# A change to a kernel

A Trainium2 kernel in Tile. Each change is traced through the code before it is run; then its result is given, and at the end why.

## The inputs

From the reference program:

~~~python
D_MODEL = 1024
BATCH = 1
SEQ = 1024
DEPTH = 2
GRID_W = 64
CTX_LEN = 256
N_MIXERS = 2
EPS = 1e-6
CHUNK = 128
A_WIDTH = 2 * D_MODEL
A_GROUPS = 8
A_GROUP_DIM = A_WIDTH // A_GROUPS
HEAD_DIM = 64
N_HEADS = D_MODEL // HEAD_DIM
N_KV_HEADS = 4
Q_PER_KV = N_HEADS // N_KV_HEADS
WINDOW = 128
BLOCK = 128
ROPE_THETA = 10000.0
N_FREQ = HEAD_DIM // 4
QKV_DIM = (N_HEADS + 2 * N_KV_HEADS) * HEAD_DIM
FFN_DIM = 2816
CONV_W = 3
N_LAYERS_A = (DEPTH + 1) // 2
N_LAYERS_B = DEPTH // 2
kernel_name = "hybrid_gmlp_swa_convglu_dit"
_drawn_inputs = setup_inputs
def setup_inputs(seed: int = 0) -> dict:
    key = jax.random.key(seed)
    ks = jax.random.split(key, 24)
    n = lambda k, shape: jax.random.normal(k, shape, jnp.float32)
    D, E, F = D_MODEL, A_WIDTH, FFN_DIM
    return {
        "x": n(ks[0], (BATCH, SEQ, D)),
        "c": n(ks[1], (BATCH, D)),
        "ctx": n(ks[2], (BATCH, CTX_LEN, D)),
        "c_ctx": n(ks[3], (D,)),
        "ada_w": n(ks[4], (DEPTH, D, 6 * D)) * (0.5 * D ** -0.5),
        "ada_b": n(ks[5], (DEPTH, 6 * D)) * 0.01,
        "norm_g": 1.0 + 0.05 * n(ks[6], (DEPTH, 4, D)),
        "a_w_in": n(ks[7], (N_LAYERS_A, D, 2 * E)) * D ** -0.5,
        "a_ln_g": 1.0 + 0.05 * n(ks[8], (N_LAYERS_A, E)),
        "a_ln_b": 0.02 * n(ks[9], (N_LAYERS_A, E)),
        "a_w_s": n(ks[10], (N_LAYERS_A, A_GROUPS, CHUNK, CHUNK)) * CHUNK ** -0.5,
        "a_b_s": 1.0 + 0.05 * n(ks[11], (N_LAYERS_A, A_GROUPS, CHUNK)),
        "a_w_out": n(ks[12], (N_LAYERS_A, E, D)) * E ** -0.5,
        "b_w_qkv": n(ks[13], (N_LAYERS_B, D, QKV_DIM)) * D ** -0.5,
        "b_b_qkv": 0.02 * n(ks[14], (N_LAYERS_B, QKV_DIM)),
        "b_sink": n(ks[15], (N_LAYERS_B, N_HEADS)),
        "b_w_o": n(ks[16], (N_LAYERS_B, N_HEADS * HEAD_DIM, D)) * (N_HEADS * HEAD_DIM) ** -0.5,
        "f_w_up": n(ks[17], (DEPTH, D, 2 * F)) * D ** -0.5,
        "f_conv_w": n(ks[18], (DEPTH, CONV_W, F)) * CONV_W ** -0.5,
        "f_conv_b": 0.02 * n(ks[19], (DEPTH, F)),
        "f_w_down": n(ks[20], (DEPTH, F, D)) * F ** -0.5,
    }
def setup_inputs(seed=0):
    import zlib
    import numpy as np
    out = dict(_drawn_inputs(seed))
    spreads = {}
    factors = {'a_ln_g': 5.141, 'a_ln_b': 8.0, 'a_b_s': 5.321, 'b_sink': 8.0, 'f_conv_b': 7.998}
    for name, (base, spread) in spreads.items():
        noise = np.random.default_rng([zlib.crc32(name.encode()), seed]).standard_normal(out[name].shape)
        drawn = base * np.exp(spread * noise) if base else spread * noise
        out[name] = __import__('jax').numpy.asarray(drawn.astype(out[name].dtype))
    for name, factor in factors.items():
        out[name] = (out[name] * factor).astype(out[name].dtype)
    return out
~~~

## The kernel

This version passes the check below.

~~~python
from contextlib import ExitStack
import numpy as np
import concourse.bass as bass
import concourse.tile as tile
from concourse import mybir
from concourse.masks import make_identity
from concourse._compat import with_exitstack
F32 = mybir.dt.float32
F32R = mybir.dt.float32r
AF = mybir.ActivationFunctionType
ALU = mybir.AluOpType
P = 128
D = 1024
KD = D // P
SEQ = 1024
CTX = 256
E = 2048
FFN = 2816
NF = FFN // P
EPS = 1e-6
BIG = 1.0e30
HD = 64
NH = 16
NKV = 4
FB = 4
@with_exitstack
def hybrid_kernel(
    ctx: ExitStack,
    tc: tile.TileContext,
    x_in, c_in, ctx_in, cctx_in, ada_w, ada_b, norm_g, w_in, ln_g, ln_b, w_s, b_s,
    w_out, w_qkv, b_qkv, sink_in, w_o, w_up, conv_w, conv_b, w_down, rope, out,
):
    nc = tc.nc
    V, S, G, T = nc.vector, nc.scalar, nc.gpsimd, nc.tensor
    const = ctx.enter_context(tc.tile_pool(name="const", bufs=1))
    sb = ctx.enter_context(tc.tile_pool(name="sb", bufs=1))
    ps = ctx.enter_context(tc.tile_pool(name="ps", bufs=1, space=bass.MemoryType.PSUM))
    dr = ctx.enter_context(tc.tile_pool(name="dr", bufs=1, space=bass.MemoryType.DRAM))
    uid = [0]
    def nm(s):
        uid[0] += 1
        return f"{s}_{uid[0]}"
    def t_raw():
        return sb.tile([P, 1024], F32, name=nm("raw"), tag="raw", bufs=3)
    def t_row(dt=F32, shape=(P, 1024)):
        return sb.tile(list(shape), dt, name=nm("row"), tag="row", bufs=7)
    def t_tmp(shape=(P, 648), dt=F32):
        return sb.tile(list(shape), dt, name=nm("tmp"), tag="tmp", bufs=8)
    def t_big(shape, dt=F32R):
        return sb.tile(list(shape), dt, name=nm("big"), tag="big", bufs=2)
    def t_act(shape=(P, 2, 644), dt=F32R):
        return sb.tile(list(shape), dt, name=nm("act"), tag="act", bufs=6)
    def t_y(shape=(P, 5, 1024), dt=F32):
        return sb.tile(list(shape), dt, name=nm("y"), tag="y", bufs=1)
    def t_acc():
        return sb.tile([P, 1024], F32, name=nm("acc"), tag="acc", bufs=2)
    def t_gate():
        return sb.tile([P, 1024], F32, name=nm("gate"), tag="gate", bufs=2)
    def t_sm(w=2):
        return sb.tile([P, w], F32, name=nm("sm"), tag="sm", bufs=24)
    def t_w(tag, dt=F32R, shape=(P, 1024)):
        return sb.tile(list(shape), dt, name=nm(tag), tag=tag, bufs=4)
    def psA(shape=(P, 2, 512)):
        return ps.tile(list(shape), F32, name=nm("psA"), tag="psA", bufs=2)
    def psB(shape=(P, 512)):
        return ps.tile(list(shape), F32, name=nm("psB"), tag="psB", bufs=4)
    def wsplit(dview, a):
        raw = t_raw()
        nc.sync.dma_start(raw.rearrange("p (a b) -> p a b", a=a), dview)
        hi, lo = t_w("wh"), t_w("wl")
        S.copy(hi, raw)
        V.tensor_sub(lo, raw, hi)
        return hi.rearrange("p (a b) -> p a b", a=a), lo.rearrange("p (a b) -> p a b", a=a)
    def w_cols(w, col):
        return wsplit(w[:, col:col + P].rearrange("(k p) n -> p k n", p=P), KD)
    def w_rows(w, row, col):
        return wsplit(w[row:row + 2 * P, col:col + 512].rearrange("(k p) n -> p k n", p=P), 2)
    def mm3(p, wh, wl, xh, xl, first, last):
        T.matmul(p, wh, xh, start=first, stop=False)
        T.matmul(p, wh, xl, start=False, stop=False)
        T.matmul(p, wl, xh, start=False, stop=last)
    vec = lambda v: v.rearrange("(k p) -> k p", p=P)
    def load_rows(dviews):
        R = sum(v.shape[0] for v in dviews)
        rows = t_tmp((P, P))
        o = 0
        for v in dviews:
            nc.sync.dma_start(rows[o:o + v.shape[0], :], v)
            o += v.shape[0]
        return rows, R
    def cols_of(rows, R, name):
        p = psB((P, P))
        T.transpose(out=p[:, :R], in_=rows[:R, :], identity=ident[:R, :R])
        cols = const.tile([P, R], F32, name=name)
        V.tensor_copy(cols, p[:, :R])
        return cols
    ident = const.tile([P, P], F32, name="ident")
    make_identity(nc, ident)
    ones = const.tile([P, P], F32, name="ones")
    G.memset(ones, 1.0)
    mhalf = const.tile([P, 1], F32, name="mhalf")
    G.memset(mhalf, -0.5)
    mone = const.tile([P, 2], F32, name="mone")
    G.memset(mone, -1.0)
    rstT = const.tile([P, 96], F32, name="rstT")
    modc = const.tile([P, 8, 2, 8], F32, name="modc")
    crows, cR = load_rows([vec(c_in[0]), vec(cctx_in)])
    adab, aR = load_rows([ada_b.rearrange("l (k p) -> (l k) p", p=P)])
    ngr, nR = load_rows([norm_g.rearrange("l i (k p) -> (l i k) p", p=P)])
    S.activation(crows[:cR, :], crows[:cR, :], AF.Silu)
    ccols = cols_of(crows, cR, "ccols")
    abcols = cols_of(adab, aR, "abcols")
    ngcols = cols_of(ngr, nR, "ngcols")
    slots = {}
    def mod_cols(l, m, s):
        if (l, m) not in slots:
            slots[(l, m)] = len(slots)
        return modc[:, slots[(l, m)], s, :]
    def finish_cols(l, m, s, p, ks):
        dst = mod_cols(l, m, s)[:, ks]
        V.tensor_tensor(out=dst, in0=p, in1=abcols[:, 48 * l + 8 * m:48 * l + 8 * m + 8][:, ks], op=ALU.add)
        if m in (1, 4):
            o = 32 * l + (0 if m == 1 else 16)
            V.scalar_tensor_tensor(out=dst, in0=dst, scalar=1.0, in1=ngcols[:, o:o + 8][:, ks],
                                   op0=ALU.add, op1=ALU.mult)
    def ada_steps(l, m, streams):
        accs = [t_acc() for _ in streams]
        for k in range(KD):
            raw = t_raw()
            nc.sync.dma_start(raw, ada_w[l, k * P:(k + 1) * P, m * D:(m + 1) * D])
            for s, acc in zip(streams, accs):
                cc = ccols[:, 8 * s + k:8 * s + k + 1]
                if k == 0:
                    V.tensor_scalar(out=acc, in0=raw, scalar1=cc, scalar2=None, op0=ALU.mult)
                else:
                    V.scalar_tensor_tensor(out=acc, in0=raw, scalar=cc, in1=acc, op0=ALU.mult, op1=ALU.add)
            yield
        if m in (2, 5):
            bb, ng = t_row(), t_row()
            nc.sync.dma_start(bb, ada_b[l, m * D:(m + 1) * D].partition_broadcast(P))
            nc.sync.dma_start(ng, norm_g[l, 1 if m == 2 else 3].partition_broadcast(P))
            for s, acc in zip(streams, accs):
                g = t_gate()
                for h in range(2):
                    hs = slice(h * 512, (h + 1) * 512)
                    p = psB()
                    T.matmul(p, ones, acc[:, hs], start=True, stop=True)
                    V.tensor_tensor(out=g[:, hs], in0=p, in1=bb[:, hs], op=ALU.add)
                V.tensor_tensor(out=g, in0=g, in1=ng, op=ALU.mult)
                gates[(l, m, s)] = g
        else:
            for s, acc in zip(streams, accs):
                p = psB()
                for k in range(KD):
                    T.matmul(p[:, k:k + 1], acc[:, k * P:(k + 1) * P], ones[:, 0:1], start=True, stop=True)
                finish_cols(l, m, s, p[:, 0:KD], slice(0, KD))
        yield
    gates = {}
    def chain(*gens):
        for g in gens:
            yield from g
    def step(gen, n=1):
        for _ in range(n):
            next(gen, None)
    xs = [None] + [dr.tile([10 * P, D], F32, name=f"xs{i}") for i in range(1, 4)]
    xT = [dr.tile([P, KD, 10 * P], F32, name=f"xT{i}") for i in range(4)]
    vscr = [dr.tile([5 * P, E], F32, name=f"vscr{i}") for i in range(2)]
    qscr = dr.tile([SEQ, 2 * D], F32, name="qscr")
    oscr = dr.tile([P, KD, 2, SEQ], F32, name="oscr")
    woscr = dr.tile([2, KD, P, 2, 512], F32, name="woscr")
    def src_row(stage, t):
        if stage == 0:
            return x_in[0, t * P:(t + 1) * P, :] if t < 8 else ctx_in[0, (t - 8) * P:(t - 7) * P, :]
        return xs[stage][t * P:(t + 1) * P, :]
    nrst = [0]
    def rstd_of(src):
        junk = t_tmp((P, 1024), mybir.dt.bfloat16)
        r = rstT[:, nrst[0]:nrst[0] + 1]
        nrst[0] += 1
        ss = t_sm(1)
        S.activation(junk, src, AF.Square, accum_out=ss)
        G.tensor_scalar(out=ss, in0=ss, scalar1=1.0 / D, scalar2=EPS, op0=ALU.mult, op1=ALU.add)
        G.tensor_tensor(out=r, in0=ss, in1=mhalf, op=ALU.pow)
        return r
    def normed(src, dst):
        r = rstd_of(src)
        G.tensor_scalar(out=dst, in0=src, scalar1=r, scalar2=0.0, op0=ALU.mult, op1=ALU.add)
    def flip(stage, t, xn):
        xt = t_row(shape=(P, KD, P))
        for q in range(2):
            p = psB((P, 4, P))
            for k in range(4):
                kk = 4 * q + k
                T.transpose(out=p[:, k, :], in_=xn[:, kk * P:(kk + 1) * P], identity=ident)
            S.copy(xt[:, 4 * q:4 * q + 4, :], p)
        S.dma_start(xT[stage][:, :, t * P:(t + 1) * P], xt)
        return xt
    def build(stage, l, mi, segs, zeros, W):
        hh, hl = t_big((P, KD, 648)), t_big((P, KD, 648))
        for k in range(KD):
            tm = t_tmp()
            for a, b in zeros:
                G.memset(tm[:, a:b], 0.0)
            for col, tok, n in segs:
                nc.sync.dma_start(tm[:, col:col + n], xT[stage][:, k, tok:tok + n])
            for col, tok, n in segs:
                s = 0 if tok < SEQ else 1
                V.tensor_scalar(out=tm[:, col:col + n], in0=tm[:, col:col + n],
                                scalar1=mod_cols(l, mi + 1, s)[:, k:k + 1], scalar2=mod_cols(l, mi, s)[:, k:k + 1],
                                op0=ALU.mult, op1=ALU.add)
            S.copy(hh[:, k, 0:W], tm[:, 0:W])
            V.tensor_sub(hl[:, k, 0:W], tm[:, 0:W], hh[:, k, 0:W])
        return hh, hl
    def halo(hb, xt, l, mi, c, col):
        tm = t_sm(KD)
        V.tensor_tensor(out=tm, in0=xt[:, :, c], in1=mod_cols(l, mi + 1, 0), op=ALU.mult)
        V.tensor_tensor(out=tm, in0=tm, in1=mod_cols(l, mi, 0), op=ALU.add)
        V.tensor_copy(hb[0][:, :, col], tm)
        V.tensor_sub(hb[1][:, :, col], tm, hb[0][:, :, col])
    def up_cols(p, w, hh, hl, c0, hw):
        wh, wl = w
        for k in range(KD):
            for i, (a, b) in enumerate(((wh, hh), (wh, hl), (wl, hh))):
                for h in range(2):
                    T.matmul(p[:, h, :hw], a[:, k, :], b[:, k, c0 + h * hw:c0 + (h + 1) * hw],
                             start=(k == 0 and i == 0), stop=(k == KD - 1 and i == 2))
    def wo_steps():
        for k in range(KD):
            raw = t_raw()
            nc.sync.dma_start(raw, w_o[0, k * P:(k + 1) * P, :])
            hi, lo = t_w("wh"), t_w("wl")
            S.copy(hi, raw)
            V.tensor_sub(lo, raw, hi)
            for z, (w, eng) in enumerate(((hi, S), (lo, G))):
                eng.dma_start(woscr[:, k, :, z, :].rearrange("h p n -> p h n"),
                              w.bitcast(F32).rearrange("p (h n) -> p h n", h=2))
            yield
    def post_norm(stage, t, y, gate, final=False, inplace=False):
        xr = t_row()
        nc.sync.dma_start(xr, src_row(stage, t))
        r = rstd_of(y)
        V.scalar_tensor_tensor(out=y, in0=y, scalar=r, in1=gate, op0=ALU.mult, op1=ALU.mult)
        V.tensor_tensor(out=xr, in0=xr, in1=y, op=ALU.add)
        if final:
            nc.sync.dma_start(out[0, t * P:(t + 1) * P, :], xr)
            return None
        xn = y if inplace else t_row()
        normed(xr, xn)
        S.dma_start(xs[stage + 1][t * P:(t + 1) * P, :], xr)
        return xn
    def down_group(w, f0, nf, acts, joff, y, first, order, last=None):
        units = {}
        def get(h, u):
            if (h, u) not in units:
                n = min(2, nf - 2 * u)
                units[(h, u)] = w_rows(w, (f0 + 2 * u) * P, h * 512)
            return units[(h, u)]
        def one(h, i):
            p = psB()
            j = joff[i]
            for f in range(nf):
                wh, wl = get(h, f // 2)
                ah, al = acts[f // 2]
                mm3(p, ah[:, f % 2, j:j + P], al[:, f % 2, j:j + P], wh[:, f % 2, :], wl[:, f % 2, :],
                    f == 0, f == nf - 1)
            yv = y[:, i, h * 512:(h + 1) * 512]
            if first:
                S.copy(yv, p)
            else:
                V.tensor_tensor(out=yv, in0=p, in1=yv, op=ALU.add)
        if last is None:
            for h in range(2):
                for i in order:
                    one(h, i)
        else:
            for n, i in enumerate(order):
                for h in range(2):
                    one(h, i)
                last(n, i)
    later = []
    def flushes():
        while later:
            later.pop(0)()
            yield
    def flush():
        for fn in later:
            fn()
        later.clear()
    def finisher(stage, tiles, y, gate, order, final, on_flip=None):
        xn = {}
        def do_flip(i):
            xt = flip(stage + 1, tiles[i], xn[i])
            if on_flip:
                on_flip(tiles[i], xt)
        def last(n, i):
            xn[i] = post_norm(stage, tiles[i], y[:, i, :], gate(tiles[i]), final)
            if final:
                return
            if n >= 2:
                do_flip(order[n - 2])
            if n == len(order) - 1:
                for m in order[-2:]:
                    later.append(lambda m=m: do_flip(m))
        return last
    LAT, MIX = [0, 1, 2, 3, 4], [5, 6, 7, 8, 9]
    hh0, hl0 = t_big((P, KD, 648)), t_big((P, KD, 648))
    xn0 = t_y()
    for i, t in enumerate(LAT):
        nc.sync.dma_start(xn0[:, i, :], src_row(0, t))
        normed(xn0[:, i, :], xn0[:, i, :])
    for qd in range(4):
        acc = t_acc()
        av = acc[:, 0:512].rearrange("p (s n) -> p s n", s=2)
        for kq in range(4):
            rv = t_act((P, 2, 2, 256), F32)
            for s in range(2):
                nc.sync.dma_start(
                    rv[:, :, s, :],
                    ada_w[0, kq * 256:(kq + 1) * 256, s * D + qd * 256:s * D + (qd + 1) * 256]
                    .rearrange("(k p) n -> p k n", p=P))
            for k in range(2):
                kk = 2 * kq + k
                cc = ccols[:, kk:kk + 1]
                if kk == 0:
                    V.tensor_scalar(out=av, in0=rv[:, k], scalar1=cc, scalar2=None, op0=ALU.mult)
                else:
                    V.scalar_tensor_tensor(out=av, in0=rv[:, k], scalar=cc, in1=av, op0=ALU.mult, op1=ALU.add)
        p = psB()
        for s in range(2):
            for k in range(2):
                T.matmul(p[:, 2 * s + k:2 * s + k + 1], av[:, s, k * P:(k + 1) * P], ones[:, 0:1],
                         start=True, stop=True)
        for s in range(2):
            finish_cols(0, s, 0, p[:, 2 * s:2 * s + 2], slice(2 * qd, 2 * qd + 2))
        for k in (2 * qd, 2 * qd + 1):
            pt = psA()
            for i in range(5):
                T.transpose(out=pt[:, i // 4, (i % 4) * P:(i % 4 + 1) * P], in_=xn0[:, i, k * P:(k + 1) * P],
                            identity=ident)
            tm = t_tmp()
            gg, sh = mod_cols(0, 1, 0)[:, k:k + 1], mod_cols(0, 0, 0)[:, k:k + 1]
            S.activation(tm[:, 0:512], pt[:, 0, :], AF.Identity, bias=sh, scale=gg)
            S.activation(tm[:, 512:640], pt[:, 1, 0:128], AF.Identity, bias=sh, scale=gg)
            S.copy(hh0[:, k, 0:640], tm[:, 0:640])
            V.tensor_sub(hl0[:, k, 0:640], tm[:, 0:640], hh0[:, k, 0:640])
    lnr, lR = load_rows([vec(ln_g[0]), vec(ln_b[0]), conv_b.rearrange("l (k p) -> (l k) p", p=P)])
    lncols = cols_of(lnr, lR, "lncols")
    lng, lnb = lncols[:, 0:16], lncols[:, 16:32]
    cbcols = [lncols[:, 32 + NF * l:32 + NF * (l + 1)] for l in range(2)]
    cwcols = []
    for l in range(2):
        r_, R_ = load_rows([conv_w[l].rearrange("i (k p) -> (i k) p", p=P)])
        cwcols.append(cols_of(r_, R_, f"cwcols{l}"))
    wsh, wsl = t_row(F32R), t_row(F32R)
    Bs = [t_row(shape=(P, 8, P)) for _ in range(2)]
    def prep_ws():
        wt = t_row()
        nc.sync.dma_start(wt.rearrange("p (g q) -> p g q", g=8), w_s[0].rearrange("g p q -> p g q"))
        wst = t_row()
        for q in range(2):
            p = psB((P, 4, P))
            for g in range(4):
                gi = 4 * q + g
                T.transpose(out=p[:, g, :], in_=wt[:, gi * P:(gi + 1) * P], identity=ident)
            qs = slice(512 * q, 512 * q + 512)
            V.tensor_copy(wst[:, qs], p.rearrange("p a b -> p (a b)"))
            S.copy(wsh[:, qs], wst[:, qs])
            V.tensor_sub(wsl[:, qs], wst[:, qs], wsh[:, qs])
        bb = t_row()
        nc.sync.dma_start(bb, b_s[0].rearrange("g p -> (g p)").partition_broadcast(P))
        for q in range(2):
            p = psB()
            T.matmul(p, ones, wst[:, 512 * q:512 * q + 512], start=True, stop=True)
            for g in range(4):
                gi = 4 * q + g
                for c in range(2):
                    f = 2 * gi + c
                    V.scalar_tensor_tensor(out=Bs[f // 8][:, f % 8, :], in0=p[:, g * P:(g + 1) * P],
                                           scalar=lnb[:, f:f + 1], in1=bb[:, gi * P:(gi + 1) * P],
                                           op0=ALU.mult, op1=ALU.add)
    def gmlp(si, hb, tiles, gate, extra, between, pre_last, on_flip=None):
        hh, hl = hb
        order = list(range(5))
        st = [t_sm(24) for _ in range(5)]
        for nb in range(4):
            pA = psA()
            pl = [psB() for _ in range(4)] + [pA[:, 0, :]]
            for u in range(4):
                wh, wl = w_rows(w_in[0], u * 256, E + nb * 512)
                for k in range(2):
                    kk = 2 * u + k
                    for i in range(5):
                        hs = slice(i * P, (i + 1) * P)
                        mm3(pl[i], hh[:, kk, hs], hl[:, kk, hs], wh[:, k, :], wl[:, k, :], kk == 0, kk == KD - 1)
                if nb > 0:
                    step(extra)
            for i in range(5):
                vt = t_tmp((P, 512))
                S.activation(vt, pl[i], AF.Gelu_apprx_tanh)
                V.bn_stats(out=st[i][:, nb * 6:(nb + 1) * 6], in_=vt)
                S.dma_start(vscr[si][i * P:(i + 1) * P, nb * 512:(nb + 1) * 512], vt)
            step(between)
        step(between, 9)
        rs, nmr = t_sm(5), t_sm(5)
        for i in range(5):
            mv = t_sm(2)
            V.bn_aggr(out=mv, in_=st[i].rearrange("p (a b) -> p a b", b=6))
            G.tensor_scalar(out=mv[:, 1:2], in0=mv[:, 1:2], scalar1=EPS, scalar2=None, op0=ALU.add)
            G.tensor_tensor(out=rs[:, i:i + 1], in0=mv[:, 1:2], in1=mhalf, op=ALU.pow)
            V.scalar_tensor_tensor(out=nmr[:, i:i + 1], in0=mv[:, 0:1], scalar=-1.0, in1=rs[:, i:i + 1],
                                   op0=ALU.mult, op1=ALU.mult)
        y = t_y()
        vn, us, acts = {}, {}, {}
        joff = [i * P for i in range(5)]
        def v_load(f):
            vs = t_tmp((P, 5, P))
            nc.sync.dma_start(vs, vscr[si][:, f * P:(f + 1) * P].rearrange("(i p) c -> p i c", p=P))
            for i in range(5):
                G.tensor_scalar(out=vs[:, i, :], in0=vs[:, i, :], scalar1=rs[:, i:i + 1],
                                scalar2=nmr[:, i:i + 1], op0=ALU.mult, op1=ALU.add)
            vh, vl = t_tmp((P, 5, P), F32R), t_tmp((P, 5, P), F32R)
            S.copy(vh, vs)
            V.tensor_sub(vl, vs, vh)
            vn[f] = (vh, vl)
        def u_part(f):
            w = w_cols(w_in[0], f * P)
            pu = psA()
            up_cols(pu, w, hh, hl, 0, 320)
            u = t_tmp((P, 2, 320))
            S.activation(u, pu[:, :, 0:320], AF.Gelu_apprx_tanh)
            us[f] = u.rearrange("p a b -> p (a b)")
        def s_part(f):
            vh, vl = vn.pop(f)
            uf = us.pop(f)
            psp = psA()
            gs = slice(f // 2 * P, (f // 2 + 1) * P)
            for i in range(5):
                mm3(psp[:, i // 4, (i % 4) * P:(i % 4 + 1) * P], vh[:, i, :], vl[:, i, :], wsh[:, gs], wsl[:, gs],
                    True, True)
            s = t_tmp((P, 5, P))
            Bf = Bs[f // 8][:, f % 8, :]
            V.scalar_tensor_tensor(out=s[:, 0:4, :], in0=psp[:, 0, :].rearrange("p (a b) -> p a b", a=4),
                                   scalar=lng[:, f:f + 1], in1=Bf.unsqueeze(1).to_broadcast([P, 4, P]),
                                   op0=ALU.mult, op1=ALU.add)
            V.scalar_tensor_tensor(out=s[:, 4, :], in0=psp[:, 1, 0:P],
                                   scalar=lng[:, f:f + 1], in1=Bf, op0=ALU.mult, op1=ALU.add)
            sf = s.rearrange("p a b -> p (a b)")
            V.tensor_tensor(out=sf, in0=sf, in1=uf, op=ALU.mult)
            if f % 2 == 0:
                acts[f // 2] = (t_act(), t_act())
            ah, al = acts[f // 2]
            S.copy(ah[:, f % 2, 0:640], sf)
            V.tensor_sub(al[:, f % 2, 0:640], sf, ah[:, f % 2, 0:640])
        def group(g, last=None):
            down_group(w_out[0], g * FB, FB, [acts[2 * g], acts[2 * g + 1]], joff, y, g == 0, order, last)
        u_part(0)
        v_load(0)
        for f in range(16):
            if f + 1 < 16:
                u_part(f + 1)
                v_load(f + 1)
            if f >= 5 and f % FB == 1:
                group(f // FB - 1)
            s_part(f)
            step(extra)
        pre_last()
        group(3, finisher(0, tiles, y, gate, order, False, on_flip))
    def ffn(l, stage, hb, W, nb, tiles, joff, gate, final, extra, pre_last, n_extra=1):
        hh, hl = hb
        hw, bw = W // 2, nb // 2
        order = list(range(len(tiles)))
        y = t_y()
        groups = [2, 4, 4, 4, 4, 4]
        pend = []
        f = 0
        cw = cwcols[l]
        def ab(f, fi, acts):
            wa = w_cols(w_up[l], f * P)
            pa = psA()
            up_cols(pa, wa, hh, hl, 0, hw)
            wb = w_cols(w_up[l], FFN + f * P)
            pb = psA()
            up_cols(pb, wb, hh, hl, 2, bw)
            a = t_tmp()
            S.copy(a[:, 0:W].rearrange("p (a b) -> p a b", a=2), pa[:, :, 0:hw])
            cv = t_tmp()
            c = cv[:, 0:nb]
            G.tensor_scalar(out=c, in0=a[:, 2:2 + nb], scalar1=cw[:, NF + f:NF + f + 1],
                            scalar2=cbcols[l][:, f:f + 1], op0=ALU.mult, op1=ALU.add)
            V.scalar_tensor_tensor(out=c, in0=a[:, 1:1 + nb], scalar=cw[:, f:f + 1], in1=c,
                                   op0=ALU.mult, op1=ALU.add)
            V.scalar_tensor_tensor(out=c, in0=a[:, 3:3 + nb], scalar=cw[:, 2 * NF + f:2 * NF + f + 1], in1=c,
                                   op0=ALU.mult, op1=ALU.add)
            S.activation(c, c, AF.Gelu_apprx_tanh)
            c2 = c.rearrange("p (a b) -> p a b", a=2)
            V.tensor_tensor(out=c2, in0=pb[:, :, 0:bw], in1=c2, op=ALU.mult)
            if fi % 2 == 0:
                acts.append((t_act(), t_act()))
            ah, al = acts[-1]
            S.copy(ah[:, fi % 2, 0:nb], c)
            V.tensor_sub(al[:, fi % 2, 0:nb], c, ah[:, fi % 2, 0:nb])
        for gi, gn in enumerate(groups):
            acts, f0 = [], f
            for fi in range(gn):
                ab(f, fi, acts)
                f += 1
                step(extra, n_extra)
                if fi == 0 and pend:
                    pend.pop()()
            if gi < len(groups) - 1:
                pend.append(lambda f0=f0, gn=gn, acts=acts, gi=gi:
                            down_group(w_down[l], f0, gn, acts, joff, y, gi == 0, order))
        pre_last()
        down_group(w_down[l], f0, gn, acts, joff, y, False, order,
                   finisher(stage, tiles, y, gate, order, final))
    hold = {}
    def gate_of(l, m):
        return lambda t: gates[(l, m, 0 if t < 8 else 1)]
    prep_ws()
    def flip0():
        for t in MIX:
            xr = t_row()
            nc.sync.dma_start(xr, src_row(0, t))
            normed(xr, xr)
            flip(0, t, xr)
            yield
    def pre_b0():
        hold["h"] = build(0, 0, 0, [(0, 5 * P, 3 * P), (3 * P, SEQ, 256)], [], 640)
    gmlp(0, (hh0, hl0), LAT, gate_of(0, 2),
         chain(ada_steps(0, 0, (1,)), ada_steps(0, 1, (1,)), ada_steps(0, 2, (0, 1))), flip0(), pre_b0)
    def pre_f0a():
        hold["h"] = build(1, 0, 3, [(2, 0, 640)], [(0, 2), (642, 644)], 644)
    def on5(t, xt):
        if t == 5:
            halo(hold["h"], xt, 0, 3, 0, 642)
    gmlp(1, hold["h"], MIX, gate_of(0, 2), chain(ada_steps(0, 3, (0, 1)), ada_steps(0, 4, (0, 1))),
         flushes(), pre_f0a, on5)
    def pre_f0b():
        hold["h2"] = build(1, 0, 3, [(1, 639, 385), (388, SEQ, 256)], [(0, 1), (386, 388), (644, 648)], 648)
    flush_at = []
    ffn_a = hold["h"]
    def fl(gen):
        for i, _ in enumerate(gen):
            if i == 0:
                flush()
            yield
    ffn(0, 1, ffn_a, 644, 640, LAT, [i * P for i in range(5)], gate_of(0, 5), False,
        fl(chain(ada_steps(0, 5, (0, 1)), ada_steps(1, 0, (0, 1)))), pre_f0b)
    def pre_qa():
        hold["h"] = build(2, 1, 0, [(0, 0, 640)], [], 640)
    ffn(0, 1, hold["h2"], 648, 644, MIX, [0, 128, 256, 386, 514], gate_of(0, 5), False,
        fl(chain(ada_steps(1, 1, (0, 1)), ada_steps(1, 3, (0,)), ada_steps(1, 4, (0,)), wo_steps())), pre_qa, 2)
    rp = t_row(shape=(P, 8, P))
    nc.sync.dma_start(rp, rope.rearrange("(t p) c -> p t c", p=P))
    bqk = t_row()
    nc.sync.dma_start(bqk, b_qkv[0, 0:1024].partition_broadcast(P))
    bkv = t_tmp((P, 512))
    nc.sync.dma_start(bkv, b_qkv[0, 1024:1536].partition_broadcast(P))
    kst = [t_act((P, 5, 256), F32) for _ in range(2)]
    VV = t_y((P, 10, NKV, P), F32R)
    def rope_apply(dst, src, t, nh, scaled):
        o = 64 if scaled else 0
        Cb = rp[:, t, o:o + 32].unsqueeze(1).to_broadcast([P, nh, 32])
        Sb = rp[:, t, o + 32:o + 64].unsqueeze(1).to_broadcast([P, nh, 32])
        sv = src.rearrange("p (h j d) -> p h j d", j=2, d=32)
        dv = dst.rearrange("p (h j d) -> p h j d", j=2, d=32)
        w1 = t_tmp((P, 2, nh, 32))
        V.tensor_tensor(out=w1[:, 0], in0=sv[:, :, 1, :], in1=Sb, op=ALU.mult)
        V.tensor_tensor(out=w1[:, 1], in0=sv[:, :, 0, :], in1=Sb, op=ALU.mult)
        for j in range(2):
            V.tensor_tensor(out=dv[:, :, j, :], in0=sv[:, :, j, :], in1=Cb, op=ALU.mult)
        V.tensor_tensor(out=dv[:, :, 0, :], in0=dv[:, :, 0, :], in1=w1[:, 0], op=ALU.subtract)
        V.tensor_tensor(out=dv[:, :, 1, :], in0=dv[:, :, 1, :], in1=w1[:, 1], op=ALU.add)
    kdup = {}
    def prep_k(t, kd=None):
        if kd is None:
            kd = t_tmp((P, NKV, 2, HD))
        kv = kst[t // 5][:, t % 5, :].rearrange("p (h d) -> p h d", h=NKV)
        for j in range(2):
            G.tensor_copy(kd[:, :, j, :], kv)
        kdup[t] = kd
    def qkv(hb, tiles, extra, hooks):
        hh, hl = hb
        for bi, blk in enumerate((2, 0, 1)):
            idx = [i for i in range(5) if blk == 2 or tiles[i] < 8]
            pA = psA() if len(idx) > 4 else None
            pl = [psB() if n < 4 else pA[:, 0, :] for n in range(len(idx))]
            for u in range(4):
                wh, wl = w_rows(w_qkv[0], u * 256, blk * 512)
                for k in range(2):
                    kk = 2 * u + k
                    for n, i in enumerate(idx):
                        hs = slice(i * P, (i + 1) * P)
                        mm3(pl[n], hh[:, kk, hs], hl[:, kk, hs], wh[:, k, :], wl[:, k, :], kk == 0, kk == KD - 1)
                step(extra)
            ws = []
            for n, i in enumerate(idx):
                w = t_tmp((P, 512))
                S.copy(w, pl[n])
                ws.append(w)
            if bi in hooks:
                hooks[bi]()
            for n, i in enumerate(idx):
                t = tiles[i]
                w = ws[n]
                if blk == 2:
                    V.tensor_tensor(out=w, in0=w, in1=bkv, op=ALU.add)
                    kd = kst[t // 5][:, t % 5, :]
                    if t < 8:
                        rope_apply(kd, w[:, 0:256], t, NKV, False)
                    else:
                        V.tensor_copy(kd, w[:, 0:256])
                    vv = w[:, 256:512].rearrange("p (h d) -> p h d", h=NKV)
                    S.copy(VV[:, t, :, 0:HD], vv)
                    V.tensor_sub(VV[:, t, :, HD:P], vv, VV[:, t, :, 0:HD])
                else:
                    V.tensor_tensor(out=w, in0=w, in1=bqk[:, blk * 512:(blk + 1) * 512], op=ALU.add)
                    qo = t_tmp((P, 512))
                    rope_apply(qo, w, t, 8, True)
                    qv = qo.rearrange("p (h d) -> p h d", h=8)
                    qq = t_row(F32R, (P, 8, 2, HD))
                    S.copy(qq[:, :, 0, :], qv)
                    V.tensor_sub(qq[:, :, 1, :], qv, qq[:, :, 0, :])
                    S.dma_start(qscr[t * P:(t + 1) * P, blk * 1024:(blk + 1) * 1024],
                                qq.rearrange("p a b c -> p (a b c)").bitcast(F32))
    g1gen = ada_steps(1, 2, (0,))
    def pre_qb():
        hold["qb"] = build(2, 1, 0, [(0, 5 * P, 3 * P), (3 * P, SEQ, 256)], [], 640)
    def pre_att():
        step(g1gen, 20)
        for pair in ((8, 9), (0, 1)):
            ka = t_acc().rearrange("p (t h j d) -> p t h j d", t=2, h=NKV, j=2)
            for n, t in enumerate(pair):
                prep_k(t, ka[:, n])
    qkv(hold["h"], LAT, g1gen, {0: flush, 2: pre_qb})
    qkv(hold["qb"], MIX, g1gen, {1: pre_att})
    KH, KL = t_big((P, NKV, 1280)), t_big((P, NKV, 1280))
    mask = const.tile([P, 640], F32, name="mask")
    G.memset(mask, 0.0)
    G.affine_select(out=mask[:, 0:384], in_=mask[:, 0:384], compare_op=ALU.is_ge, fill=BIG, base=0,
                    pattern=[[1, 384]], channel_multiplier=-1)
    G.affine_select(out=mask[:, 0:384], in_=mask[:, 0:384], compare_op=ALU.is_ge, fill=BIG, base=256,
                    pattern=[[-1, 384]], channel_multiplier=1)
    snk = const.tile([P, NH], F32, name="snk")
    nc.sync.dma_start(snk, sink_in[0].partition_broadcast(P))
    nsnk = const.tile([P, NH], F32, name="nsnk")
    V.tensor_scalar(out=nsnk, in0=snk, scalar1=-1.0, scalar2=None, op0=ALU.mult)
    def build_k(t):
        p = psB((P, NKV, P))
        kd = kdup.pop(t)
        for g in range(NKV):
            T.transpose(out=p[:, g, :], in_=kd[:, g].rearrange("p a b -> p (a b)"), identity=ident)
        cs = slice(t * P, (t + 1) * P)
        S.copy(KH[:, :, cs], p)
        V.tensor_sub(KL[:, :, cs], p, KH[:, :, cs])
    geo = []
    for j in range(8):
        k0, k1 = max(j - 1, 0), min(j + 1, 7)
        geo.append((k0, list(range(k0, k1 + 1)) + [8, 9]))
    qrows, qst, at = {}, {}, {}
    def q_load(j, b):
        qr = t_row()
        nc.sync.dma_start(qr, qscr[j * P:(j + 1) * P, b * 1024:(b + 1) * 1024])
        qrows[(j, b)] = qr
    def q_prep(j, g):
        pq = psB((P, 4, P))
        qr = qrows[(j, g // 2)]
        for h in range(4):
            c = (4 * (g % 2) + h) * P
            T.transpose(out=pq[:, h, :], in_=qr[:, c:c + P], identity=ident)
        qs = t_tmp((P, 4, P), F32R)
        S.copy(qs, pq)
        qst[(j, g)] = qs
    def att_a(j, g, pr):
        k0, kts = geo[j]
        NL, NK = (len(kts) - 2) * P, len(kts) * P
        mk_ = mask[:, (k0 - j + 1) * P:(k0 - j + 1) * P + NL]
        h0 = 4 * g + 2 * pr
        qs = qst[(j, g)]
        sl = psA()
        sc = psB((P, 2, 256))
        for h in range(2):
            lh = qs[:, 2 * pr + h, :]
            T.matmul(sl[:, h, 0:NL], lh, KH[:, g, k0 * P:k0 * P + NL], start=True, stop=False)
            T.matmul(sl[:, h, 0:NL], lh, KL[:, g, k0 * P:k0 * P + NL], start=False, stop=True)
            T.matmul(sc[:, h, :], lh, KH[:, g, 1024:1280], start=True, stop=False)
            T.matmul(sc[:, h, :], lh, KL[:, g, 1024:1280], start=False, stop=True)
        mx, es, dn = t_sm(4), t_sm(2), t_sm(2)
        Pt = [t_tmp((P, 640)), t_w("wl", F32, (P, 640))]
        for h in range(2):
            V.tensor_tensor_reduce(out=Pt[h][:, 0:NL], in0=sl[:, h, 0:NL], in1=mk_, scale=1.0,
                                   scalar=nsnk[:, h0 + h:h0 + h + 1], op0=ALU.add, op1=ALU.min,
                                   accum_out=mx[:, 2 + h:3 + h])
            V.tensor_tensor_reduce(out=Pt[h][:, NL:NK], in0=sc[:, h, :], in1=mask[:, 384:640], scale=1.0,
                                   scalar=mx[:, 2 + h:3 + h], op0=ALU.add, op1=ALU.min, accum_out=mx[:, h:h + 1])
        G.tensor_tensor(out=es, in0=snk[:, h0:h0 + 2], in1=mx[:, 0:2], op=ALU.add)
        for h in range(2):
            S.activation(Pt[h][:, 0:NK], Pt[h][:, 0:NK], AF.Exp, bias=mx[:, h:h + 1], scale=-1.0,
                         accum_out=dn[:, h:h + 1])
        S.activation(es, es, AF.Exp)
        G.tensor_tensor(out=dn, in0=dn, in1=es, op=ALU.add)
        V.reciprocal(out=dn, in_=dn)
        for h in range(2):
            G.tensor_scalar(out=Pt[h][:, 0:NK], in0=Pt[h][:, 0:NK], scalar1=dn[:, h:h + 1], scalar2=0.0,
                            op0=ALU.mult, op1=ALU.add)
        at[(j, g, pr)] = Pt
    def att_b(j, g, pr):
        nk = len(geo[j][1])
        Pt = at[(j, g, pr)]
        PTh, PTl = t_act((P, 5, 2, P)), t_act((P, 5, 2, P))
        for a in range(0, nk, 2):
            n = min(2, nk - a)
            pt = psB((P, 2, 2, P))
            for b in range(n):
                for h in range(2):
                    T.transpose(out=pt[:, b, h, :], in_=Pt[h][:, (a + b) * P:(a + b + 1) * P], identity=ident)
            S.copy(PTh[:, a:a + n], pt[:, 0:n])
            V.tensor_sub(PTl[:, a:a + n], pt[:, 0:n], PTh[:, a:a + n])
        at[(j, g, pr)] = (PTh, PTl)
    orow = {}
    def att_c(j, g, pr):
        kts = geo[j][1]
        nk = len(kts)
        if j not in orow:
            orow[j] = t_row(shape=(P, KD, P))
        o = orow[j]
        PTh, PTl = at.pop((j, g, pr))
        po = psB((P, 2, P))
        for a in range(nk):
            lv = VV[:, kts[a], g, :]
            T.matmul(po, lv, PTh[:, a], start=(a == 0), stop=False)
            T.matmul(po, lv, PTl[:, a], start=False, stop=(a == nk - 1))
        ol = t_tmp((P, 2, P))
        S.copy(ol[0:HD], po[HD:P])
        for h in range(2):
            V.tensor_tensor(out=o[h * HD:(h + 1) * HD, 2 * g + pr, :], in0=po[0:HD, h, :], in1=ol[0:HD, h, :],
                            op=ALU.add)
        if g == 3 and pr == 1:
            oh, ol_ = t_row(F32R, (P, KD, P)), t_row(F32R, (P, KD, P))
            S.copy(oh, o)
            V.tensor_sub(ol_, o, oh)
            cs = slice(j * P, (j + 1) * P)
            S.dma_start(oscr[:, :, 0, cs], oh.bitcast(F32))
            G.dma_start(oscr[:, :, 1, cs], ol_.bitcast(F32))
    queue = []
    def o_steps(b, onf=None, small=False):
        tiles = [2 * b, 2 * b + 1]
        ys = [t_acc(), t_acc()]
        for h in range(2):
            pacc = [psB(), psB()] if small else psA()
            pacc = pacc if small else [pacc[:, 0, :], pacc[:, 1, :]]
            oc = None
            for k in range(KD):
                w = t_w("wh", F32R, (P, 2, 512))
                nc.sync.dma_start(w.bitcast(F32), woscr[h, k])
                if k % 2 == 0:
                    oc = sb.tile([P, 2, 2, 256], F32R, name=nm("oc"), tag="raw", bufs=3)
                    nc.sync.dma_start(oc.bitcast(F32), oscr[:, k:k + 2, :, b * 256:(b + 1) * 256])
                for i in range(2):
                    hs = slice(i * P, (i + 1) * P)
                    mm3(pacc[i], oc[:, k % 2, 0, hs], oc[:, k % 2, 1, hs], w[:, 0], w[:, 1],
                        k == 0, k == KD - 1)
                yield
            for i in range(2):
                S.copy(ys[i][:, h * 512:(h + 1) * 512], pacc[i])
        for i in range(2):
            xn = post_norm(2, tiles[i], ys[i], gates[(1, 2, 0)], inplace=True)
            queue.append([3, lambda t=tiles[i], xn=xn: flip_on(t, xn)])
        yield
    def flip_on(t, xn):
        xt = flip(3, t, xn)
        if t == 4:
            halo(hold["f1a"], xt, 1, 3, 0, 514)
    def drain(force=False):
        for q in queue:
            q[0] -= 1
        while queue and (force or queue[0][0] <= 0):
            queue.pop(0)[1]()
    for t in (8, 9, 0, 1):
        build_k(t)
    q_load(0, 0)
    q_load(0, 1)
    pairs = [(j, g, pr) for j in range(8) for g in range(4) for pr in range(2)]
    LB, LC, LO = 2, 3, 2
    og = chain(*[o_steps(b) for b in range(3)])
    q_prep(0, 0)
    n_pairs = len(pairs)
    for i in range(n_pairs + LC):
        if i < n_pairs:
            j, g, pr = pairs[i]
            if j < 7 and pr == 1 and g in (1, 3):
                q_load(j + 1, g // 2)
            if pr == 1 and i + 1 < n_pairs:
                q_prep(*pairs[i + 1][:2])
            att_a(j, g, pr)
            if j + 2 < 8:
                if g == 0 and pr == 1:
                    prep_k(j + 2)
                if g == 2 and pr == 0:
                    build_k(j + 2)
        if LB <= i < n_pairs + LB:
            att_b(*pairs[i - LB])
        if LC <= i:
            att_c(*pairs[i - LC])
        if i >= 15 + LC + LO:
            step(og)
        drain()
        if i == n_pairs - 1:
            hold["f1a"] = build(3, 1, 3, [(2, 0, 512)], [(0, 2), (514, 516)], 516)
    for _ in range(80):
        drain()
        if next(og, 0) == 0:
            break
    while queue:
        drain()
    def late():
        for _ in o_steps(3, small=True):
            yield
        for _ in range(5):
            drain()
            yield
    def pre_f1b():
        hold["h"] = build(3, 1, 3, [(1, 511, 513)], [(0, 1), (514, 516)], 516)
    ffn(1, 3, hold["f1a"], 516, 512, [0, 1, 2, 3], [i * P for i in range(4)], gate_of(1, 5), True,
        chain(late(), ada_steps(1, 5, (0,))), pre_f1b, 2)
    ffn(1, 3, hold["h"], 516, 512, [4, 5, 6, 7], [i * P for i in range(4)], gate_of(1, 5), True,
        iter(()), lambda: None)
_INS = ['x', 'c', 'ctx', 'c_ctx', 'ada_w', 'ada_b', 'norm_g', 'a_w_in', 'a_ln_g', 'a_ln_b', 'a_w_s', 'a_b_s',
        'a_w_out', 'b_w_qkv', 'b_b_qkv', 'b_sink', 'b_w_o', 'f_w_up', 'f_conv_w', 'f_conv_b', 'f_w_down']
_OUTS = [((1, 1024, 1024), 'float32')]
def _rope_table():
    n_freq = HD // 4
    pos = np.arange(SEQ)
    inv = (np.float32(10000.0) ** (-(np.arange(n_freq, dtype=np.float32) / np.float32(n_freq)))).astype(np.float32)
    row = (pos // 64).astype(np.float32)
    col = (pos % 64).astype(np.float32)
    ang = np.concatenate([row[:, None] * inv, col[:, None] * inv], axis=-1).astype(np.float32)
    cos, sin = np.cos(ang), np.sin(ang)
    sc = np.float32(-(HD ** -0.5))
    return np.ascontiguousarray(np.concatenate([cos, sin, cos * sc, sin * sc], axis=-1).astype(np.float32))
def kernel(**inputs):
    import numpy as _np
    import concourse.bacc as _bacc
    import concourse.tile as _tile
    from concourse import mybir as _mybir
    from concourse.bass_utils import run_bass_kernel_spmd as _run
    nc = _bacc.Bacc("TRN2", target_bir_lowering=False, num_devices=1)
    arrays, args = {}, []
    data = {name: _np.ascontiguousarray(inputs[name]) for name in _INS}
    data["rope"] = _rope_table()
    for name in _INS + ["rope"]:
        a = data[name]
        arrays[f"in_{name}_dram"] = a
        args.append(nc.dram_tensor(f"in_{name}_dram", a.shape, _mybir.dt.from_np(a.dtype), kind="ExternalInput").ap())
    for i, (shape, dtype) in enumerate(_OUTS):
        dt = _mybir.dt.from_np(_np.dtype(dtype))
        args.append(nc.dram_tensor(f"out_{i}_dram", shape, dt, kind="ExternalOutput").ap())
    with _tile.TileContext(nc) as tc:
        hybrid_kernel(tc, *args)
    r = _run(nc, [arrays], core_ids=[0])
    got = tuple(r.results[0][f"out_{i}_dram"] for i in range(len(_OUTS)))
    return got[0]
~~~

## The check

Each version is built for the chip and then run in the instruction-level simulator with its race detector on. The run must end, and the outputs must be finite and agree with the reference within bounds. A version can fail by a data race, a semaphore race, a deadlock, NaN or inf, wrong values, a read of memory that it has not written, or a refusal by the build. The simulator fills memory that was never written with NaN and refuses most reads of bytes that still belong to an earlier tile. Tile gives a tile its slot at its first write; tiles of one tag take their slots in the order in which the code first writes them, while other ready work may be reordered; a deadlock over slots is found when the kernel is built.

## Change 1, to the kernel above

~~~diff
--- before.py
+++ after.py
@@ -235,12 +235,12 @@
                 eng.dma_start(woscr[:, k, :, z, :].rearrange("h p n -> p h n"),
                               w.bitcast(F32).rearrange("p (h n) -> p h n", h=2))
             yield
-    def post_norm(stage, t, y, gate, final=False, inplace=False):
+    def post_norm(stage, t, y, gate, final=False, inplace=False, eng=V):
         xr = t_row()
         nc.sync.dma_start(xr, src_row(stage, t))
         r = rstd_of(y)
         V.scalar_tensor_tensor(out=y, in0=y, scalar=r, in1=gate, op0=ALU.mult, op1=ALU.mult)
-        V.tensor_tensor(out=xr, in0=xr, in1=y, op=ALU.add)
+        eng.tensor_tensor(out=xr, in0=xr, in1=y, op=ALU.add)
         if final:
             nc.sync.dma_start(out[0, t * P:(t + 1) * P, :], xr)
             return None
@@ -268,15 +268,11 @@
                 S.copy(yv, p)
             else:
                 V.tensor_tensor(out=yv, in0=p, in1=yv, op=ALU.add)
-        if last is None:
-            for h in range(2):
-                for i in order:
-                    one(h, i)
-        else:
+        for h in range(2):
             for n, i in enumerate(order):
-                for h in range(2):
-                    one(h, i)
-                last(n, i)
+                one(h, i)
+                if h == 1 and last is not None:
+                    last(n, i)
     later = []
     def flushes():
         while later:
@@ -293,7 +289,7 @@
             if on_flip:
                 on_flip(tiles[i], xt)
         def last(n, i):
-            xn[i] = post_norm(stage, tiles[i], y[:, i, :], gate(tiles[i]), final)
+            xn[i] = post_norm(stage, tiles[i], y[:, i, :], gate(tiles[i]), final, eng=V if final or n == 0 else G)
             if final:
                 return
             if n >= 2:
@@ -307,19 +303,23 @@
     xn0 = t_y()
     for i, t in enumerate(LAT):
         nc.sync.dma_start(xn0[:, i, :], src_row(0, t))
-        normed(xn0[:, i, :], xn0[:, i, :])
-    for qd in range(4):
+        r = rstd_of(xn0[:, i, :])
+        V.tensor_scalar(out=xn0[:, i, :], in0=xn0[:, i, :], scalar1=r, scalar2=None, op0=ALU.mult)
+    k0 = 0
+    for nk in (1, 1, 2, 2, 2):
+        wd = nk * P
         acc = t_acc()
-        av = acc[:, 0:512].rearrange("p (s n) -> p s n", s=2)
-        for kq in range(4):
-            rv = t_act((P, 2, 2, 256), F32)
+        av = acc[:, 0:2 * wd].rearrange("p (s n) -> p s n", s=2)
+        kc = 4 // nk
+        for kq in range(KD // kc):
+            rv = t_act((P, kc, 2, wd), F32)
             for s in range(2):
                 nc.sync.dma_start(
                     rv[:, :, s, :],
-                    ada_w[0, kq * 256:(kq + 1) * 256, s * D + qd * 256:s * D + (qd + 1) * 256]
+                    ada_w[0, kq * kc * P:(kq + 1) * kc * P, s * D + k0 * P:s * D + k0 * P + wd]
                     .rearrange("(k p) n -> p k n", p=P))
-            for k in range(2):
-                kk = 2 * kq + k
+            for k in range(kc):
+                kk = kc * kq + k
                 cc = ccols[:, kk:kk + 1]
                 if kk == 0:
                     V.tensor_scalar(out=av, in0=rv[:, k], scalar1=cc, scalar2=None, op0=ALU.mult)
@@ -327,12 +327,12 @@
                     V.scalar_tensor_tensor(out=av, in0=rv[:, k], scalar=cc, in1=av, op0=ALU.mult, op1=ALU.add)
         p = psB()
         for s in range(2):
-            for k in range(2):
+            for k in range(nk):
                 T.matmul(p[:, 2 * s + k:2 * s + k + 1], av[:, s, k * P:(k + 1) * P], ones[:, 0:1],
                          start=True, stop=True)
         for s in range(2):
-            finish_cols(0, s, 0, p[:, 2 * s:2 * s + 2], slice(2 * qd, 2 * qd + 2))
-        for k in (2 * qd, 2 * qd + 1):
+            finish_cols(0, s, 0, p[:, 2 * s:2 * s + nk], slice(k0, k0 + nk))
+        for k in range(k0, k0 + nk):
             pt = psA()
             for i in range(5):
                 T.transpose(out=pt[:, i // 4, (i % 4) * P:(i % 4 + 1) * P], in_=xn0[:, i, k * P:(k + 1) * P],
@@ -343,6 +343,7 @@
             S.activation(tm[:, 512:640], pt[:, 1, 0:128], AF.Identity, bias=sh, scale=gg)
             S.copy(hh0[:, k, 0:640], tm[:, 0:640])
             V.tensor_sub(hl0[:, k, 0:640], tm[:, 0:640], hh0[:, k, 0:640])
+        k0 += nk
     lnr, lR = load_rows([vec(ln_g[0]), vec(ln_b[0]), conv_b.rearrange("l (k p) -> (l k) p", p=P)])
     lncols = cols_of(lnr, lR, "lncols")
     lng, lnb = lncols[:, 0:16], lncols[:, 16:32]
@@ -451,16 +452,19 @@
             ah, al = acts[f // 2]
             S.copy(ah[:, f % 2, 0:640], sf)
             V.tensor_sub(al[:, f % 2, 0:640], sf, ah[:, f % 2, 0:640])
+        groups = [(0, 2), (2, 4), (6, 4), (10, 6)]
         def group(g, last=None):
-            down_group(w_out[0], g * FB, FB, [acts[2 * g], acts[2 * g + 1]], joff, y, g == 0, order, last)
+            f0, n = groups[g]
+            down_group(w_out[0], f0, n, [acts[m] for m in range(f0 // 2, (f0 + n) // 2)], joff, y, g == 0, order,
+                       last)
         u_part(0)
         v_load(0)
         for f in range(16):
             if f + 1 < 16:
                 u_part(f + 1)
                 v_load(f + 1)
-            if f >= 5 and f % FB == 1:
-                group(f // FB - 1)
+            if f in (3, 7, 11):
+                group((f - 3) // 4)
             s_part(f)
             step(extra)
         pre_last()
@@ -470,7 +474,7 @@
         hw, bw = W // 2, nb // 2
         order = list(range(len(tiles)))
         y = t_y()
-        groups = [2, 4, 4, 4, 4, 4]
+        groups = [4, 4, 4, 4, 6]
         pend = []
         f = 0
         cw = cwcols[l]
@@ -746,20 +750,30 @@
     def o_steps(b, onf=None, small=False):
         tiles = [2 * b, 2 * b + 1]
         ys = [t_acc(), t_acc()]
+        wts, ocs = {}, {}
+        def load(i):
+            if i >= 2 * KD:
+                return
+            h, k = divmod(i, KD)
+            w = t_w("wh", F32R, (P, 2, 512))
+            nc.sync.dma_start(w.bitcast(F32), woscr[h, k])
+            wts[i] = w
+            if k % 2 == 0:
+                oc = sb.tile([P, 2, 2, 256], F32R, name=nm("oc"), tag="raw", bufs=3)
+                nc.sync.dma_start(oc.bitcast(F32), oscr[:, k:k + 2, :, b * 256:(b + 1) * 256])
+                ocs[i] = ocs[i + 1] = oc
+        load(0)
+        load(1)
+        yield
         for h in range(2):
             pacc = [psB(), psB()] if small else psA()
             pacc = pacc if small else [pacc[:, 0, :], pacc[:, 1, :]]
-            oc = None
             for k in range(KD):
-                w = t_w("wh", F32R, (P, 2, 512))
-                nc.sync.dma_start(w.bitcast(F32), woscr[h, k])
-                if k % 2 == 0:
-                    oc = sb.tile([P, 2, 2, 256], F32R, name=nm("oc"), tag="raw", bufs=3)
-                    nc.sync.dma_start(oc.bitcast(F32), oscr[:, k:k + 2, :, b * 256:(b + 1) * 256])
+                load(h * KD + k + 2)
+                w, oc = wts.pop(h * KD + k), ocs[h * KD + k]
                 for i in range(2):
                     hs = slice(i * P, (i + 1) * P)
-                    mm3(pacc[i], oc[:, k % 2, 0, hs], oc[:, k % 2, 1, hs], w[:, 0], w[:, 1],
-                        k == 0, k == KD - 1)
+                    mm3(pacc[i], oc[:, k % 2, 0, hs], oc[:, k % 2, 1, hs], w[:, 0], w[:, 1], k == 0, k == KD - 1)
                 yield
             for i in range(2):
                 S.copy(ys[i][:, h * 512:(h + 1) * 512], pacc[i])
~~~

### Trace

1. Hunks, in diff order.
- post_norm: the residual add on `xr`, `y` takes an engine argument.
- down_group: order is always h outer, i inner, with `last` called during h == 1; changes the lifetimes of "wh"/"wl" units.
- finisher: the add goes to G unless final or n == 0.
- Prologue: xn0 scaled on V; chunks (1,1,2,2,2) in place of 4×2; `rv` shape (P,kc,2,wd), tag "act"; indices into `av`, `p`, `modc`.
- gmlp: groups (0,2),(2,4),(6,4),(10,6), issued at f = 3, 7, 11 and at the end; tags "act", "wh", "wl".
- ffn: groups [4,4,4,4,6]; tag "act"; number of `step(extra)` calls.
- o_steps: loads run two ahead in "wh" and "raw"; one extra `yield` per b.

2. G add. `xr` ("row") and `y[:, i, :]` are both fp32 SBUF, so GPSIMD touches no PSUM. Its inputs come from a DMA and a V instruction. `normed(xr, xn)` later reads `xr` on G on the same partitions, behind `S.activation`. Tile tracks these accesses. Legal.

3. Prologue. nk=1: wd=128, kc=4, two kq trips, rows 0:512 and 512:1024, `rv` = 4·2·128·4 = 4096 B. nk=2: wd=256, kc=2, four trips, 4096 B. Both fit the act size 2·644·4 = 5152 B. kk runs 0..7 in both cases. k0 goes 0,1,2,4,6 and ends at 8. For nk=1 the matmuls write `p` columns 0 and 2, and `finish_cols` reads `p[:, 0:1]` and `p[:, 2:3]`, both written. Each one-column matmul has start and stop set; clearing the bits leaves the data (the Trainium skill, "PSUM — Partial Sum Buffer"). s=0 is the shift and s=1 the scale, as before. Closed.

4. gmlp "act" slots (6). s_part(0) writes acts[0] (2 tiles) and s_part(2) writes acts[1] (4 live). At f=3 group(0) reads acts[0]; s_part(4) writes acts[2]. s_part(6) writes acts[3]: live are acts[1..3] = 6, since acts[0] was freed by group(0), issued earlier. At f=7 group(1) reads acts[1], acts[2], which cover f=2..5 and are complete. s_part(8) writes acts[4] and s_part(10) acts[5]: live are 3,4,5 = 6. At f=11 group(2) reads acts[3], acts[4] (f=6..9). s_part(12) and s_part(14) leave 5,6,7 = 6 live. group(3) reads f=10..15. Coverage is 2+4+4+6 = 16, and `first` holds only for g=0. Fits exactly.

5. down_group with nf=6. Each h needs 3 units, each one "wh", one "wl" and one "raw" tile. h=0: one(0,0) loads 3 units. h=1: the first unit takes the fourth slot, and the other two wait for h=0 units. Those are released after one(0,4), whose matmuls precede one(1,0) in program order. No cycle. Rows for ffn's last group: f0=16, u=2 gives rows 2560:2816, inside FFN = 2816. For w_out: f0=10, u=2 gives 1792:2048. In range. `last(n, i)` follows one(1,i), and one(0,i) is already done, so the `y` row is complete.

6. ffn "act" slots. Group 0 holds 4 tiles. fi=0 of group 1 adds 2 (6 live), then `pend` issues down_group(0), which frees 4 before fi=2 writes. In the last group, fi=0 gives 6 live, down_group(3) frees 4, and fi=2 and fi=4 bring it to 6. The total f count is 22 = NF, so the `step(extra)` call counts stay 22 and 44.

7. Does the extra generator still finish in the first ffn of layer 1? It has 44 steps. o_steps(3) now yields 1+16+1 = 18, `late` adds 5, and ada_steps(1,5) needs 9: 32 ≤ 44. `gates[(1,5,0)]` exists before the finisher. The drains: queue counters of 3 reach 0 on the third of five drains, so tiles 6 and 7 flip before `pre_f1b`.

8. o_steps timing against `oscr`. `step(og)` starts at i=20. oscr for row j is written by att_c of pair 8j+7, at i = 8j+10: j=1 at 18, j=3 at 34, j=5 at 50, j=7 at 66. b=0 loads at i=20 need j=0,1, which are written. b=0 has 18 yields, at i=20..37. b=1 preloads at i=38 ≥ 34. b=2 preloads at i=56 ≥ 50. b=3 runs after the loop. load(8) and load(9) are the h=1 weights, `divmod` gives k=0,1, and `ocs[i+1]` covers odd k. Reads follow writes.

9. Does the shift break `build(3, ...)` at i=63? It reads xT[3] tokens 0:512, tiles 0..3. With the extra yields, b=1's final segment (copies, post_norm, queue) runs at i=38+17 = 55. The drain in that iteration takes the counter to 2, then to 1 at i=56 and 0 at i=57. Both flips are issued at 57, before 63. b=0 flips at 39. For tile 4: b=2 takes 11 steps at i=56..66 and the rest in the 80-trip loop, so `flip_on(4)` finds `hold["f1a"]` set at 63. `while queue` empties the queue. The in-place `ys` use "acc" (2 slots): b=1's first write to `ys` comes at step 10 (i=47), after the flips at 39. Closed.

10. Prefetch slots during attention. At trip k, load(k+2) is written while w[k] and w[k+1] are live: 3 of 4 "wh" slots, and attention uses only "wl" for Pt. "raw": at even k the live tiles are oc(k) and oc(k+2), 2 of 3, with the previous tile's readers already issued.

11. Prefetch slots inside ffn (b=3, two steps after each `ab`). After trip k yields, w[k+1] and w[k+2] are held, with their readers after the next `ab`. `ab` needs `wa` and `wb` hi tiles: 2+2 = 4 slots, and `wa` is released before anything later needs it. The deciding case is `pend.pop()()` at f=4: 10 steps are done, the preload plus trips 0..8, so w[9] and w[10] are held. down_group(0), nf=4, needs 2 units live per h, giving 4 slots. wa and wb of f=4 are released by matmuls issued earlier. The h=1 units wait on the h=0 units, whose readers precede them on PE. Exactly 4, no cycle. "raw": step 10 ran load(10), so oc(8) (read again at trip 9) and oc(10) are held, leaving one slot. Each wsplit raw is released by its own copy and subtraction, which need a wh slot freed by earlier matmuls, so the loads serialise but proceed. At f=8, step 18 has finished o_steps and nothing is held at the next `pend`. PSUM: `pacc` for h=1 holds 2 of 4 psB, and `one` cycles the other two. Slots are assigned from a free pool.

12. Space. No tile exceeds its tag's existing maximum, and no bufs count changed.

13. Weighing. No read precedes its write, coverage of f and k is complete, and the new G operands are legal. The riskiest new access is the held `wts`/`ocs` tiles across down_group(0) at f=4 in the first layer-1 ffn. It is closed by `groups = [4, 4, 4, 4, 6]` keeping that group at two units, which fills "wh" to exactly 4 and "raw" to exactly 3. A slot deadlock at build is the residual risk. A pass is forecast.

Verdict before the run: it passes the check (chance of passing: 77 in 100).

### Result

The version passed the check.

## Why change 1 passed

A near version deadlocked:

~~~text
DeadlockException: Deadlock detected!
Tile wh_509_3362 (needed by I-3364, InstTensorCopy from kernel.py::71) is waiting for a slot of tag 'wh' of pool 'sb' (bufs=4); all of that tag's slots are held by wh_496_3312, wh_499_3324, wh_502_3336, wh_506_3350.
Tile raw_574_3718 (needed by I-3719, InstDMACopy from kernel.py::69) is waiting for a slot of tag 'raw' of pool 'sb' (bufs=3); all of that tag's slots are held by raw_508_3360, raw_511_3372, raw_571_3682.
If the tiles on a line above must be live at the same time, raise bufs= for their tag or give some of them another tag.
  line 876, in kernel: with _tile.TileContext(nc) as tc:
~~~

From that version to this one:

~~~diff
--- before.py
+++ after.py
@@ -269,13 +269,9 @@
             else:
                 V.tensor_tensor(out=yv, in0=p, in1=yv, op=ALU.add)
-        if last is None:
-            for h in range(2):
-                for i in order:
-                    one(h, i)
-        else:
+        for h in range(2):
             for n, i in enumerate(order):
-                for h in range(2):
-                    one(h, i)
-                last(n, i)
+                one(h, i)
+                if h == 1 and last is not None:
+                    last(n, i)
     later = []
     def flushes():
~~~

The deciding place is the last down_group call of gmlp and ffn, where the change raises nf to 6 through `(10, 6)` and `groups = [4, 4, 4, 4, 6]`. That call needs 3 weight units per half, each holding one "wh" tile, and `t_w` has `bufs=4`. The deciding rule, from the code and stated again in the message: tiles of a tag that must be live together cannot outnumber its slots.

The nest `for h in range(2):` outside `for n, i in enumerate(order):` keeps it right. Every reader of the h=0 units comes before one(1,0), so one half's 3 units are freed without any h=1 matmul.

The near version kept `for h in range(2): one(h, i)` inside the i loop. `units` caches each unit for all i, so 2×3 = 6 must stay live. The message fits: four "wh" tiles held, wh_509_3362 waiting. The `nm` counter steps by 3 per `wsplit` and by 1 more for the `psB()` of one(1,0), so 496, 499, 502 and 506 match the three h=0 units and the first h=1 unit, which only later i release, while the PE cannot finish one(1,0). raw_508_3360 and raw_511_3372 match the fifth and sixth units' loads by the same count, so the "raw" line follows from the first. The passing kernel had that order with nf=4 in every final group: 2×2 = 4 units, an exact fit.

On a chip. No chip run of this version is shown, and a pass in the simulator leaves that open.

The trace in hindsight. Step 5 decided it: 3 units per half, the fourth slot to the first h=1 unit, the other two freed by matmuls that precede one(1,0). Step 13 ranked the prefetch held across down_group at f=4 (step 11: 2+2 = 4 "wh", 3 "raw") as the riskiest place, while the near version shows the break in the nf=6 group of step 5; the trace did not count the 6 units that the old order would need. The pass settles the residual doubt of step 13: the build found no slot deadlock at the exact fits of steps 4, 6 and 11. No step rested on left-out lines.

To carry over. When a change enlarges a group whose weight tiles are cached and reused across an inner loop, count the tiles of each tag live at once under the loop order of every call path, the finishing one included, and compare with `bufs`.
